# A change to a kernel

A Trainium2 kernel in Tile. Each change is traced through the code before it is run; then its result is given, and at the end why.

## The inputs

From the reference program:

~~~python
D_MODEL = 1024
BATCH = 1
SEQ = 128
DEPTH = 2
DEC_BATCH = 1
DEC_SEQ = 256
PAST_LEN = 128
GRID_W = 64
HEAD_DIM = 128
A_HEADS = 4
A_DK = 128
A_DV = 128
SHORT_CONV = 5
DELTA_CHUNK = 64
B_Q_HEADS = 4
B_KV_HEADS = 2
WINDOW = 128
ATTN_BLOCK = 128
C_HEADS = 4
C_DK = 128
C_DV = 256
GATE_RANK = 16
GATE_NORM = 16.0
GLA_CHUNK = 16
D_FF = 2816
ROPE_THETA = 10000.0
EPS = 1e-6
N_MOD = 9
N_EVEN = (DEPTH + 1) // 2
N_ODD = DEPTH // 2
EVEN_SIZES = (2 * A_HEADS * A_DK + A_HEADS * A_DV, A_HEADS * A_DV, 2 * A_HEADS, 2 * A_HEADS,
              B_Q_HEADS * HEAD_DIM, B_KV_HEADS * HEAD_DIM, B_KV_HEADS * HEAD_DIM)
EVEN_IN = sum(EVEN_SIZES)
EVEN_MIX = A_HEADS * A_DV + B_Q_HEADS * HEAD_DIM
ODD_SIZES = (C_HEADS * C_DK, C_HEADS * C_DK, C_HEADS * C_DV, C_HEADS * C_DV, 2 * GATE_RANK)
ODD_IN = sum(ODD_SIZES)
ODD_MIX = C_HEADS * C_DV
F32 = jnp.float32
kernel_name = 'hybrid_diffusion_deltanet_swa_gla_step'
~~~

The reference program's inputs, by name, type and shape:

~~~text
x_prompt: float32 [1, 128, 1024]
x_sample: float32 [1, 256, 1024]
state_delta: float32 [1, 1, 2, 4, 128, 128]
cache_k: float32 [1, 1, 128, 2, 128]
cache_v: float32 [1, 1, 128, 2, 128]
state_gla: float32 [1, 1, 2, 4, 128, 256]
c: float32 [1, 1024]
c_ctx: float32 [1024]
norm_g: float32 [2, 3, 1024]
ada_w: float32 [2, 1024, 9216]
ada_b: float32 [2, 9216]
ffn_w_gu: float32 [2, 2, 1024, 5632]
ffn_w_down: float32 [2, 2, 2816, 1024]
even_w_in: float32 [1, 1024, 3088]
even_conv: float32 [1, 5, 1536]
even_a_log: float32 [1, 2, 4]
even_dt_bias: float32 [1, 2, 4]
even_onorm: float32 [1, 128]
even_sink: float32 [1, 4]
even_w_out: float32 [1, 1024, 1024]
odd_w_in: float32 [1, 1024, 3104]
odd_w_gate: float32 [1, 2, 16, 512]
odd_gate_bias: float32 [1, 2, 512]
odd_onorm: float32 [1, 256]
odd_w_out: float32 [1, 1024, 1024]
final_g: float32 [1024]
~~~

## The kernel

This version passes the check below. Parts that the changes do not touch are left out, as marked.

~~~python
from contextlib import ExitStack
from itertools import chain
import concourse.bass as bass
import concourse.tile as tile
from concourse import mybir
from concourse._compat import with_exitstack
F32 = mybir.dt.float32
F32R = mybir.dt.float32r
BF16 = mybir.dt.bfloat16
U32 = mybir.dt.uint32
AF = mybir.ActivationFunctionType
ALU = mybir.AluOpType
AX = mybir.AxisListType
PSUM = bass.MemoryType.PSUM
D = 1024
KD = 8
NP = 128
NS = 256
T = NP + NS
TC = T + 2
NF = 22
EPS = 1e-6
STREAMS = ((0, 0, NP), (1, NP, T))
class Net:
    def __init__(self, ctx, tc, a):
        self.ctx, self.tc, self.nc, self.a = ctx, tc, tc.nc, a
        pool = lambda name, bufs, **kw: ctx.enter_context(tc.tile_pool(name=name, bufs=bufs, **kw))
        self.const = pool("const", 1)
        self.ring = pool("ring", 3)
        self.adar = pool("adar", 2)
        self.keep = pool("keep", 1)
        self.dram = pool("dram", 1, space=bass.MemoryType.DRAM)
        self.small = pool("small", 2)
        self.tmp = pool("tmp", 2)
        self.acc = pool("acc", 3, space=PSUM)
        self.ps = pool("ps", 4, space=PSUM)
        self.pa = pool("pa", 1, space=PSUM)
        self.n = 0
        self.setup()
    def name(self, s):
        self.n += 1
        return f"{s}{self.n}"
    def setup(self):
        nc, a = self.nc, self.a
        self.x = self.keep.tile([128, KD, T], F32, tag="x", name="x")
        self.hh = self.keep.tile([128, KD, TC], F32R, name="hh")
        self.hl = self.keep.tile([128, KD, TC], F32R, name="hl")
        self.mod = self.keep.tile([128, 144, 2], F32, name="mod")
        self.ssum = self.keep.tile([128, T], F32, name="ssum")
        self.rb = self.keep.tile([128, TC], F32, name="rb")
        cond = self.const.tile([128, KD, 2], F32, name="cond")
        nc.sync.dma_start(cond, a["cond"])
        self.cs = self.const.tile([128, KD, 32], F32, name="cs")
        nc.vector.memset(self.cs, 0.0)
        nc.scalar.activation(self.cs[:, :, 0:2], cond, AF.Silu)
        self.vec = self.const.tile([128, 7, KD], F32, name="vec")
        nc.sync.dma_start(self.vec, a["vec"])
        self.adab = self.const.tile([128, 144], F32, name="adab")
        nc.sync.dma_start(self.adab, a["adab"])
        self.ident = self.const.tile([128, 128], F32, name="ident")
        nc.sync.dma_start(self.ident, a["ident"])
        self.ones = self.const.tile([128, 128], F32, name="ones")
        nc.vector.memset(self.ones, 1.0)
        nc.vector.memset(self.rb[:, T:TC], 1.0)
    def spill(self):
        self.xd = self.dram.tile([128, KD, T], F32, tag="xd", name=self.name("xd"))
        for k in range(0, KD, 4):
            self.nc.sync.dma_start(self.xd[:, k:k + 4], self.x[:, k:k + 4])
        return self.keep.tile([128, KD * T], F32, tag="x", name=self.name("hold"))
    def unspill(self):
        self.x = self.keep.tile([128, KD, T], F32, tag="x", name=self.name("x"))
        for k in range(0, KD, 2):
            self.nc.sync.dma_start(self.x[:, k:k + 2], self.xd[:, k:k + 2])
    def ada(self, c, pool=None):
        nc = self.nc
        ps = self.pa.tile([128, 512], F32, tag="pa", name=self.name("ada"))
        for k in range(KD):
            for gg in range(2):
                w = (pool or self.adar).tile([128, 1024], F32, tag="aw", name=self.name("aw"))
                nc.sync.dma_start(w, self.a["adaw"][c, k, gg])
                for g in range(2):
                    lo = 64 * gg + 32 * g
                    nc.tensor.matmul(ps[lo:lo + 32], self.cs[:, k, :], w[:, 512 * g:512 * g + 512],
                                     start=k == 0, stop=k == KD - 1)
            if k < KD - 1:
                yield
        sb = self.adar.tile([128, 1024], F32, tag="aw", name=self.name("adasb"))[:, 0:512]
        nc.scalar.copy(sb, ps)
        pt = self.pa.tile([128, 512], F32, tag="pa", name=self.name("adat"))
        for t in range(4):
            nc.tensor.transpose(pt[:, 128 * t:128 * t + 128], sb[:, 128 * t:128 * t + 128], self.ident)
        sl = slice(16 * c, 16 * c + 16)
        nc.vector.tensor_tensor(
            self.mod[:, sl, :].rearrange("p (g t) s -> p g t s", g=4),
            pt.rearrange("p (t g s) -> p g t s", t=4, g=4)[:, :, :, 0:2],
            self.adab[:, sl].rearrange("p (g t) -> p g t", g=4).unsqueeze(3).to_broadcast([128, 4, 4, 2]), op=ALU.add)
        yield
    def m(self, l, i):
        i = KD * (9 * l + i)
        return self.mod[:, i:i + KD, :]
    def split_w(self, src, n, to=None):
        nc = self.nc
        w = self.ring.tile([128, 1024], F32, tag="w", bufs=3, name=self.name("w"))
        nc.sync.dma_start(w[:, 0:n], src)
        wh, wl = to or [self.ring.tile([128, 1024], F32R, tag=t, bufs=2, name=self.name(t)) for t in ("wh", "wl")]
        nc.scalar.copy(wh[:, 0:n], w[:, 0:n])
        nc.vector.tensor_tensor(wl[:, 0:n], w[:, 0:n], wh[:, 0:n].bitcast(F32), op=ALU.subtract)
        return wh, wl
    def split(self, hi, lo, src):
        self.nc.scalar.copy(hi, src)
        self.nc.vector.tensor_tensor(lo, src, hi.bitcast(F32), op=ALU.subtract)
    def products(self, out, w, xh, xl, nk, m, first, last, k0=0):
        wh, wl = w
        for k in range(nk):
            sl = slice(k * m, k * m + m)
            for i, (s, mv) in enumerate(((wl, xh), (wh, xl), (wh, xh))):
                self.nc.tensor.matmul(out, s[:, sl], mv[:, k0 + k], start=first and k == 0 and i == 0,
                                      stop=last and k == nk - 1 and i == 2)
    def proj(self, src, m=128):
        w = src if isinstance(src, tuple) else self.split_w(src, KD * m)
        p = self.acc.tile([128, 512], F32, tag="acc", name=self.name("acc"))
        self.products(p[0:m, 0:TC], w, self.hh, self.hl, KD, m, True, True)
        return p[0:m, 0:TC]
    def scaled(self, p, t=None):
        if t is None:
            t = self.tmp.tile([128, TC], F32, tag="tg", name=self.name("tg"))
        m = p.shape[0]
        self.nc.vector.tensor_tensor(t[0:m], p, self.rb[0:m], op=ALU.mult)
        return t
    def proj_to(self, dst, src):
        t = self.scaled(self.proj(src))
        for s, lo, hi in STREAMS:
            self.nc.scalar.activation(dst[:, lo:hi], t[:, lo:hi], AF.Identity, bias=t[:, T + s:T + s + 1])
    def bank(self, tag="ps"):
        if tag == "pa":
            return self.pa.tile([128, 512], F32, tag="pa", name=self.name("pa"))
        if tag == "acc":
            return self.acc.tile([128, 512], F32, tag="acc", name=self.name("acc"))
        return self.ps.tile([128, 512], F32, tag=tag, name=self.name(tag))
    def out_proj(self, src, mh, ml, gate, after=None, early={}):
        for mm in range(4):
            w = early.get(mm) or self.split_w(src[mm], 1024)
            for i in range(2):
                p = self.bank("acc")
                wi = tuple(t[:, 512 * i:512 * i + 512] for t in w)
                self.products(p[:, 0:T], wi, mh, ml, 4, 128, True, True)
                self.residual(p, 2 * mm + i, gate)
                if after:
                    after(2 * mm + i)
    def begin_norm(self, l, i, shift, scale):
        nc = self.nc
        self.gs = self.small.tile([128, KD, 2], F32, tag="gs", name=self.name("gs"))
        nc.vector.scalar_tensor_tensor(self.gs, self.m(l, scale), 1.0,
                                       self.vec[:, 3 * l + i, :].unsqueeze(2).to_broadcast([128, KD, 2]),
                                       op0=ALU.add, op1=ALU.mult)
        self.split(self.hh[:, :, T:TC], self.hl[:, :, T:TC], self.m(l, shift))
    def norm_tile(self, k, square=True):
        nc = self.nc
        for s, lo, hi in STREAMS:
            nc.scalar.activation(self.hh[:, k, lo:hi], self.x[:, k, lo:hi], AF.Copy, scale=self.gs[:, k, s:s + 1])
        for s, lo, hi in STREAMS:
            nc.vector.scalar_tensor_tensor(self.hl[:, k, lo:hi], self.x[:, k, lo:hi], self.gs[:, k, s:s + 1],
                                           self.hh[:, k, lo:hi].bitcast(F32), op0=ALU.mult, op1=ALU.subtract)
        if square:
            self.square_tile(k)
    def rsqrt(self, v):
        nc = self.nc
        shape = list(v.shape)
        r = self.small.tile(shape, F32, tag="rsq_r", name=self.name("rsq"))
        t = self.small.tile(shape, F32, tag="rsq_t", name=self.name("rsq"))
        nc.scalar.activation(t, v, AF.Sqrt)
        nc.vector.reciprocal(r, t)
        nc.vector.tensor_tensor(t, r, r, op=ALU.mult)
        nc.vector.tensor_tensor(t, t, v, op=ALU.mult)
        nc.vector.tensor_scalar(t, t, -0.5, 1.5, op0=ALU.mult, op1=ALU.add)
        nc.vector.tensor_tensor(r, r, t, op=ALU.mult)
        return r
    def square_tile(self, k):
        nc = self.nc
        if k == 0:
            nc.scalar.activation(self.ssum, self.x[:, k], AF.Square)
            return
        sq = self.tmp.tile([128, T], F32, tag="sq", name=self.name("sq"))
        nc.scalar.activation(sq, self.x[:, k], AF.Square)
        if k < KD - 1:
            nc.vector.tensor_tensor(self.ssum, self.ssum, sq, op=ALU.add)
        else:
            self.sq = sq
    def end_norm(self):
        nc = self.nc
        p = self.ps.tile([128, 512], F32, tag="ps", name=self.name("ss"))
        for b in range(3):
            for i, q in enumerate((self.ssum, self.sq)):
                nc.tensor.matmul(p[:, b:b + 1], q[:, 128 * b:128 * b + 128], self.ones[:, 0:1], start=i == 0, stop=i == 1)
        v = self.small.tile([128, 3], F32, tag="sv", name=self.name("sv"))
        nc.vector.tensor_scalar(v, p[:, 0:3], 1.0 / D, EPS, op0=ALU.mult, op1=ALU.add)
        rs = self.rsqrt(v)
        dg = self.tmp.tile([128, 3, 128], F32, tag="sq", name=self.name("dg"))
        for b in range(3):
            nc.vector.tensor_scalar(dg[:, b], self.ident, rs[:, b:b + 1], None, op0=ALU.mult)
        p = self.ps.tile([128, 512], F32, tag="ps", name=self.name("rb"))
        nc.tensor.matmul(p[:, 0:T], self.ones, dg, start=True, stop=True)
        nc.scalar.copy(self.rb[:, 0:T], p[:, 0:T])
    def residual(self, p, k, gate, y_only=False):
        nc = self.nc
        for s, lo, hi in STREAMS:
            nc.vector.scalar_tensor_tensor(self.x[:, k, lo:hi], p[:, lo:hi], gate[:, k, s:s + 1],
                                           self.x[:, k, lo:hi], op0=ALU.mult, op1=ALU.add)
    def ffn(self, f, l, gate, after, side=iter(())):
        nc = self.nc
        hg = self.small.tile([128, KD, 2], F32, tag="hg", name=self.name("hg"))
        with self.tc.tile_pool(name=self.name("ffn"), bufs=1) as pool:
            ah = pool.tile([128, NF // 2, T], F32R, name=self.name("ah"))
            al = pool.tile([128, NF // 2, T], F32R, name=self.name("al"))
            work = lambda tag, n: pool.tile([128, n], F32, tag=tag, bufs=2, name=self.name(tag))
            for half in range(2):
                for jj in range(NF // 2):
                    j = half * (NF // 2) + jj
                    pg = self.proj(self.a["wgu"][f, 2 * j])
                    tg = self.scaled(pg)
                    sg = work("sg", T)
                    for s, lo, hi in STREAMS:
                        nc.scalar.activation(sg[:, lo:hi], tg[:, lo:hi], AF.Silu, bias=tg[:, T + s:T + s + 1])
                    pu = self.proj(self.a["wgu"][f, 2 * j + 1])
                    tu = self.scaled(pu, work("tu", TC))
                    a32 = work("a32", T)
                    for s, lo, hi in STREAMS:
                        nc.vector.scalar_tensor_tensor(a32[:, lo:hi], tu[:, lo:hi], tu[:, T + s:T + s + 1],
                                                       sg[:, lo:hi], op0=ALU.add, op1=ALU.mult)
                    self.split(ah[:, jj], al[:, jj], a32)
                    next(side, None)
                if half == 0:
                    nc.vector.tensor_scalar(hg, self.m(l, gate), 0.5, None, op0=ALU.mult)
                else:
                    after(None)
                for m in range(KD):
                    p = self.acc.tile([128, 512], F32, tag="acc", name=self.name("acc"))
                    for c0, c1 in ((0, 6), (6, 11)):
                        w = self.split_w(self.a["wdn"][f, half, m, :, c0:c1], (c1 - c0) * 128)
                        self.products(p[:, 0:T], w, ah, al, c1 - c0, 128, c0 == 0, c1 == 11, k0=c0)
                    self.residual(p, m, hg)
                    next(side, None)
                    if half == 1:
                        after(m)
    def norm_after(self, l, i, shift, scale):
        def f(m):
            if m is None:
                self.begin_norm(l, i, shift, scale)
            else:
                self.norm_tile(m)
                if m == KD - 1:
                    self.end_norm()
        return f
class Even:
    def __init__(self, n, o, late, after):
        self.n, self.o, self.late = n, o, late
        self.nc, self.a = n.nc, n.a
        self.after = after
    def t(self, shape, tag, bufs=1, dt=F32):
        return self.pool.tile(shape, dt, tag=tag, bufs=bufs, name=self.n.name(tag))
    def tl(self, shape, tag, bufs, dt=F32):
        return self.late.tile(shape, dt, tag=tag, bufs=bufs, name=self.n.name(tag))
    def weights(self):
        self.early = {}
        for j, tag, bufs in ((0, "LA", 6), (1, "LA", 6), (2, "LA", 6), (8, "XT", 2), (9, "BR", 2)):
            to = tuple(self.tl([128, 1024], tag, bufs, F32R) for _ in range(2))
            self.early[j] = self.n.split_w(self.a["evw"][j], 1024, to=to)
            yield
    def run(self, side):
        with self.n.tc.tile_pool(name="even", bufs=1) as self.pool:
            self.steps(side)
    def steps(self, side):
        n, a = self.n, self.a
# ... lines 274 to 288 left out
        self.attention_inputs(1)
        for d, b in ((0, 1), (1, 2), (0, 2), (1, 1)):
            self.group(d, b)
        on = [self.normed(b) for b in range(3)]
        self.attention(0)
        self.attention(1)
        gate = n.m(0, 5)
        n.unspill()
        n.out_proj(a["evo"][1], self.mh, self.ml, gate)
        self.mh = self.t([128, 4, T], "mh", dt=F32R)
        self.ml = self.t([128, 4, T], "ml", dt=F32R)
        n.nc.scalar.activation(self.gate, self.gate, AF.Silu)
        for b in range(3):
            self.merge(b, on[b])
        for _ in side:
            pass
        self.after(None)
        n.out_proj(a["evo"][0], self.mh, self.ml, gate, self.after)
    def load(self):
        n, nc, a = self.n, self.nc, self.a
# ... lines 309 to 314 left out
        nc.sync.dma_start(self.tri, a["tri"])
        self.lev = self.t([128, 2, 2, 128], "lev", dt=BF16)
        nc.sync.dma_start(self.lev, a["lev"])
        self.bd = self.t([128, 128], "bd", dt=BF16)
        nc.sync.dma_start(self.bd, a["bd"])
        self.cm = self.t([128, 5, 16], "cm")
        nc.sync.dma_start(self.cm, a["cm"])
        row = [self.t([128, 12, 128], "mh"), self.t([128, 4, 128], "ml")]
        nc.sync.dma_start(row[0], a["row"][:, 0:12])
        nc.sync.dma_start(row[1], a["row"][:, 12:16])
# ... lines 325 to 327 left out
    def project(self, blocks):
# ... lines 329 to 336 left out
        for j in blocks:
            t = n.scaled(n.proj(self.early.get(j) or a["evw"][j]))
            c = self.qk[:, j // 2, j % 2] if j < 8 else self.v[:, j - 8]
            for s, lo, hi in STREAMS:
                nc.scalar.activation(c[:, lo + 2 + 2 * s:hi + 2 + 2 * s], t[:, lo:hi], AF.Identity,
                                     bias=t[:, T + s:T + s + 1])
            if j < 8:
                self.conv(j)
    def conv(self, j):
        n, nc = self.n, self.nc
        c = self.qk[:, j // 2, j % 2] if j < 8 else self.v[:, j - 8]
        r = n.tmp.tile([128, TC], F32, tag="xg", name=n.name("cv"))
        nc.scalar.activation(r, c[:, 0:TC], AF.Copy, scale=self.convw[:, j, 0:1])
        for i in range(1, 5):
            nc.vector.scalar_tensor_tensor(r, c[:, i:i + TC], self.convw[:, j, i:i + 1], r, op0=ALU.mult, op1=ALU.add)
        nc.scalar.activation(c[:, 0:TC], r, AF.Silu)
    def write_strength(self):
        n, nc, a = self.n, self.nc, self.a
        t = n.scaled(n.proj(a["evba"], 16))
        ba = n.tmp.tile([16, T], F32, tag="sq", name=n.name("ba"))
        for s, lo, hi in STREAMS:
            nc.scalar.activation(ba[:, lo:hi], t[0:16, lo:hi], AF.Identity, bias=t[0:16, T + s:T + s + 1])
        p = n.bank()
        for b in range(3):
            nc.tensor.transpose(p[:, 16 * b:16 * b + 16], ba[:, 128 * b:128 * b + 128], n.ident[0:16, 0:16])
        self.ba = self.t([128, 3, 16], "ban")
        nc.vector.tensor_copy(self.ba, p[:, 0:48].rearrange("p (b c) -> p b c", b=3))
    def scalars(self):
        n, nc = self.n, self.nc
        sc = lambda name: self.t([128, 3, 8], name)
        bc = lambda v: v.unsqueeze(1).to_broadcast([128, 3, 8])
        V = nc.vector
        beta = sc("beta")
        nc.scalar.activation(beta, self.ba[:, :, 0:8], AF.Exp, scale=-1.0)
        V.tensor_scalar(beta, beta, 1.0, None, op0=ALU.add)
        V.reciprocal(beta, beta)
        x = sc("gx")
        V.tensor_tensor(x, self.ba[:, :, 8:16], bc(self.dtb), op=ALU.add)
        e = sc("ge")
        nc.scalar.activation(e, x, AF.Abs)
        nc.scalar.activation(e, e, AF.Exp, scale=-1.0)
        y = sc("gy")
        V.tensor_scalar(y, e, 2.0, None, op0=ALU.add)
        V.reciprocal(y, y)
        V.tensor_tensor(y, y, e, op=ALU.mult)
        y2 = sc("gy2")
        V.tensor_tensor(y2, y, y, op=ALU.mult)
        p = sc("gp")
        V.tensor_scalar(p, y2, 1.0 / 17, None, op0=ALU.mult)
        for i in range(15, 1, -2):
            V.scalar_tensor_tensor(p, p, 1.0 / i, y2, op0=ALU.add, op1=ALU.mult)
        V.scalar_tensor_tensor(p, p, 1.0, y, op0=ALU.add, op1=ALU.mult)
        V.tensor_scalar(x, x, 0.0, None, op0=ALU.max)
        V.scalar_tensor_tensor(p, p, 2.0, x, op0=ALU.mult, op1=ALU.add)
        ea = self.t([128, 8], "ea")
        nc.scalar.activation(ea, self.alog, AF.Exp)
        g = self.g = sc("g")
        V.scalar_tensor_tensor(g, p, -1.0, bc(ea), op0=ALU.mult, op1=ALU.mult)
        ps = n.bank()
        for d in range(2):
            nc.tensor.matmul(ps[:, 12 * d:12 * d + 12], self.tri[:, d], g[:, :, 4 * d:4 * d + 4], start=True, stop=True)
        nc.tensor.matmul(ps[:, 24:48], n.ones, g.rearrange("p b c -> p (b c)"), start=True, stop=True)
        gc = self.gc = sc("gc")
        V.tensor_copy(gc.rearrange("p b (d h) -> p d b h", d=2),
                      ps[:, 0:24].rearrange("p (d b h) -> p d b h", d=2, b=3))
        ngc = self.ngc = sc("ngc")
        V.tensor_scalar(ngc, gc, -1.0, None, op0=ALU.mult)
        gt = sc("gt")
        V.tensor_copy(gt, ps[:, 24:48].rearrange("p (b c) -> p b c", b=3))
        egc, self.ekd, self.egt = sc("egc"), sc("ekd"), sc("egt")
        self.egc = egc
        V.tensor_tensor(self.ekd, gt, gc, op=ALU.subtract)
        nc.scalar.activation(self.ekd, self.ekd, AF.Exp)
        nc.scalar.activation(egc, gc, AF.Exp)
        nc.scalar.activation(self.egt, gt, AF.Exp)
        ps = n.bank()
        for h in range(4):
            for z in range(2):
                sq = n.tmp.tile([128, TC], F32, tag="xg", name=n.name("sqk"))
                nc.scalar.activation(sq, self.qk[:, h, z, 0:TC], AF.Square)
                for b in range(3):
                    i = z * 12 + b * 4 + h
                    nc.tensor.matmul(ps[:, i:i + 1], sq[:, self.col(b)], n.ones[:, 0:1], start=True, stop=True)
        r2 = self.t([128, 24], "r2")
        V.tensor_scalar(r2, ps[:, 0:24], EPS, None, op0=ALU.add)
        self.qeps = self.t([128, 3, 4], "qeps")
        V.tensor_scalar(self.qeps.rearrange("p b h -> p (b h)"), r2[:, 12:24], 128 * EPS, None, op0=ALU.mult)
        r1 = n.rsqrt(r2[:, 0:12])
        V.tensor_tensor(r2[:, 0:12], r1, r1, op=ALU.mult)
        self.br, self.br2, self.nbe = sc("br"), sc("br2"), sc("nbe")
        hb = lambda v: v.rearrange("p (b h) -> p b h", b=3).unsqueeze(2).to_broadcast([128, 3, 2, 4])
        dd = lambda v: v.rearrange("p b (d h) -> p b d h", d=2)
        V.tensor_tensor(dd(self.br), dd(beta), hb(r1), op=ALU.mult)
        V.tensor_tensor(dd(self.br2), dd(beta), hb(r2[:, 0:12]), op=ALU.mult)
        V.scalar_tensor_tensor(self.nbe, self.br2, -1.0, egc, op0=ALU.mult, op1=ALU.mult)
    def col(self, b):
        lo = (0, 130, 258)[b]
        return slice(lo, lo + 128)
    def prepare(self, b):
        n, nc = self.n, self.nc
        V = nc.vector
# ... lines 438 to 441 left out
        for hp in range(2):
            p = n.bank()
            for i in range(2):
                h = 2 * hp + i
                nc.tensor.matmul(p[:, 256 * i:256 * i + 256], self.qk[:, h, 0, c], self.qk[:, h, :, c],
                                 start=True, stop=True)
            pk.append(p.rearrange("p (h z c) -> p h z c", h=2, z=2))
        for d in range(2):
            gr = n.bank().rearrange("p (h c) -> p h c", h=4)
            for h in range(4):
                nc.tensor.matmul(gr[:, h], self.g[:, b, 4 * d + h:4 * d + h + 1].to_broadcast([128, 128]),
                                 self.tri[:, d], start=True, stop=True)
            LA = self.tl([128, 2, 4, 128], "LA", 6)
            L, A = self.L[d, b], self.A[d, b] = LA[:, 0], LA[:, 1]
# ... lines 456 to 464 left out
    def solve(self):
        n, nc = self.n, self.nc
        V = nc.vector
        Lc = self.t([128, 2, 12, 16], "asc", bufs=2)
        X = self.X16 = self.t([128, 2, 12, 16], "X16")
        V.tensor_copy(X.rearrange("p d m c -> p (d m) c"), self.cm[:, 4].unsqueeze(1).to_broadcast([128, 24, 16]))
        for d in range(2):
            c32 = n.tmp.tile([128, 12, 32], F32, tag="xg", name=n.name("c32"))
# ... lines 473 to 476 left out
            hi = n.tmp.tile([128, 12, 16], F32, tag="sq", name=n.name("hi"))
# ... lines 478 to 481 left out
        def span(t, k, w):
            lo = k if w == 1 else 0
            return bass.AP(t.tensor, t.offset + lo, [list(t.ap[0]), [192 + 15 - k - lo, 2], [16, 12],
                                                     [0 if w == 1 else 1, k + 1]])
        for k in range(15):
# ... lines 487 to 493 left out
            u = n.tmp.tile([128, 2, 12, 16], F32, tag="sq", name=n.name("u"))
# ... lines 495 to 497 left out
    def group(self, d, b):
        n, nc = self.n, self.nc
        V = nc.vector
        c = self.col(b)
        L, A = self.L[d, b], self.A[d, b]
        bank4 = lambda: n.bank().rearrange("p (h c) -> p h c", h=4)
        four = lambda v: v.unsqueeze(1).to_broadcast([128, 4, 128])
        XX = self.tl([128, 2, 4, 128], "XT", 2)
        X, XT = XX[:, 0], XX[:, 1]
        BR = self.tl([128, 2, 4, 128], "BR", 2)
        B, R = BR[:, 0], BR[:, 1]
# ... lines 509 to 529 left out
        first, last = slice(0, 64), slice(64, 128)
# ... lines 531 to 545 left out
        S = self.S[:, d]
        if b:
# ... lines 548 to 550 left out
            for h in range(4):
                V.scalar_tensor_tensor(R[:, h], p[:, h], self.nbe[:, b, 4 * d + h:4 * d + h + 1], R[:, h],
                                       op0=ALU.mult, op1=ALU.add)
        p = bank4()
        for h in range(4):
            nc.tensor.matmul(p[:, h], XT[:, h], R[:, h], start=True, stop=True)
        W = self.t([128, 4, 128], "W", bufs=2)
        nc.scalar.copy(W, p)
        p = bank4()
        for h in range(4):
            nc.tensor.matmul(p[:, h], A[:, h], W[:, h], start=True, stop=True)
        o = self.ob.get(b)
        if o is None:
            o = self.ob[b] = self.t([128, 4, 128], f"ob{b}")
            nc.scalar.copy(o, p)
        else:
            V.tensor_tensor(o, p, o, op=ALU.add)
        if b:
            p = bank4()
            for h in range(4):
                nc.tensor.matmul(p[:, h], self.qk[:, h, 1, c], S[:, h], start=True, stop=True)
            for h in range(4):
                V.scalar_tensor_tensor(o[:, h], p[:, h], self.egc[:, b, 4 * d + h:4 * d + h + 1], o[:, h],
                                       op0=ALU.mult, op1=ALU.add)
        if b == 0 or b == 1 + d:
            p = bank4()
# ... lines 577 to 579 left out
            for h in range(4):
                nc.scalar.activation(kd[:, h], p[:, h], AF.Copy, scale=self.ekd[:, b, 4 * d + h:4 * d + h + 1])
            p = bank4()
            for h in range(4):
                nc.tensor.matmul(p[:, h], kd[:, h], W[:, h], start=True, stop=True)
            if b:
                for h in range(4):
                    V.scalar_tensor_tensor(S[:, h], S[:, h], self.egt[:, b, 4 * d + h:4 * d + h + 1], p[:, h],
                                           op0=ALU.mult, op1=ALU.add)
            else:
                so = B
                nc.scalar.copy(so, p)
                nc.sync.dma_start(self.o["sdel"][d], so)
    def normed(self, b):
        n, nc = self.n, self.nc
        o = self.ob[b]
        ss = self.t([128, 4], "oss", bufs=2)
        junk = self.t([128, 128], "junk")
        for h in range(4):
            nc.scalar.activation(junk, o[:, h], AF.Square, accum_out=ss[:, h:h + 1])
        nc.vector.scalar_tensor_tensor(ss, ss, 1.0 / 128, self.qeps[:, b], op0=ALU.mult, op1=ALU.add)
        r = n.rsqrt(ss)
        for h in range(4):
            nc.vector.tensor_scalar(o[:, h], o[:, h], r[:, h:h + 1], None, op0=ALU.mult)
        return o
    def attention_inputs(self, g):
        n, nc, a = self.n, self.nc, self.a
        V = nc.vector
        if g == 0:
# ... lines 609 to 612 left out
            nc.sync.dma_start(self.perm, a["perm"])
            self.am = self.t([128, 2, 384], "am", dt=BF16)
            nc.sync.dma_start(self.am, a["am"])
            self.ck = self.t([128, 2, 128], "ck")
# ... lines 617 to 625 left out
        vT = n.tmp.tile([128, T], F32, tag="xg", name=n.name("avT"))
        n.proj_to(vT, a["evw"][13 + 4 * g])
        p = n.bank("acc")
        for b in range(3):
            nc.tensor.transpose(p[:, 128 * b:128 * b + 128], vT[:, 128 * b:128 * b + 128], n.ident)
# ... lines 631 to 638 left out
        for dst, src in ((kr, kT[:, NP:T]), (qr[:, 0], qT[:, 0, NP:T]), (qr[:, 1], qT[:, 1, NP:T])):
            p = n.bank("acc")
            nc.tensor.matmul(p[:, 0:NS], self.perm, src, start=True, stop=True)
            rs = n.tmp.tile([128, NS], F32, tag="xg", name=n.name("rs"))
            V.tensor_tensor(rs, p[:, 0:NS], self.rope[:, 1], op=ALU.mult)
# ... lines 644 to 646 left out
    def attention(self, g):
        n, nc = self.n, self.nc
        V = nc.vector
# ... lines 650 to 653 left out
        scale = 128 ** -0.5
        for b in range(3):
            tok = slice(128 * b, 128 * b + 128)
            for i in range(2):
# ... lines 658 to 662 left out
                P = self.t([128, 384], "asc", bufs=2)
# ... lines 664 to 684 left out
                PT = self.t([128, 384], "aPT", bufs=2)
# ... lines 686 to 689 left out
    def gates(self):
        n, nc, a = self.n, self.nc, self.a
        self.gate = self.t([128, 4, T], "gate")
        for h in range(4):
            n.proj_to(self.gate[:, h], a["evw"][20 + h])
    def merge(self, b, on):
        n, nc = self.n, self.nc
        p = n.bank().rearrange("p (h c) -> p h c", h=4)
        tok = slice(128 * b, 128 * b + 128)
        for h in range(4):
            nc.tensor.transpose(p[:, h], on[:, h], n.ident)
        m = self.t([128, 4, 128], "W", bufs=2)
        nc.vector.scalar_tensor_tensor(m, p, self.onorm, self.gate[:, :, tok], op0=ALU.mult, op1=ALU.mult)
        n.split(self.mh[:, :, tok], self.ml[:, :, tok], m)
class Odd:
    def __init__(self, n, o, late, after):
        self.n, self.o, self.late = n, o, late
        self.nc, self.a = n.nc, n.a
        self.after = after
    def t(self, shape, tag, bufs=1, dt=F32):
        return self.pool.tile(shape, dt, tag=tag, bufs=bufs, name=self.n.name(tag))
    def tl(self, shape, tag, dt=F32):
        return self.late.tile(shape, dt, tag=tag, bufs=1, name=self.n.name(tag))
    def weights(self):
        self.early = {}
        halves = [t[:, 1024 * i:1024 * i + 1024] for tag, k in (("Q", 2), ("S1", 2), ("vn", 3), ("mhl", 3))
                  for t in [self.tl([128, 1024 * k], tag, F32R)] for i in range(k)]
        for j in range(len(halves) // 2):
            self.early[j] = self.n.split_w(self.a["odw"][j], 1024, to=(halves[2 * j], halves[2 * j + 1]))
            yield
    def run(self, side):
        with self.n.tc.tile_pool(name="odd", bufs=1) as self.pool:
            self.steps(side)
    def steps(self, side):
        n = self.n
        self.load()
# ... lines 726 to 733 left out
        for _ in scores:
            pass
        gate = n.m(1, 5)
        self.operands(1)
        for _ in side:
# ... lines 739 to 745 left out
        n.out_proj(self.a["odo"][1], self.mh[1], self.ml[1], gate, self.after, early)
    def operands(self, half):
        if half == 0:
            m = self.tl([128, 2, 4, T], "mhl", F32R)
            self.mh, self.ml = [m[:, 0]], [m[:, 1]]
        else:
            self.mh.append(self.t([128, 4, T], "G0", dt=F32R))
            self.ml.append(self.t([128, 4, T], "G1", dt=F32R))
        g = self.gate[half]
        self.nc.scalar.activation(g, g, AF.Silu)
        for b in range(3):
            self.output(half, b)
    def load(self):
        n, nc, a = self.n, self.nc, self.a
        self.tri = self.t([128, 2, 128], "tri")
        nc.sync.dma_start(self.tri, a["tri"])
        self.pair = self.t([128, 6, 32], "pair", dt=U32)
        nc.sync.dma_start(self.pair, a["pair"])
        self.onorm = self.t([128, 2], "onorm")
        nc.sync.dma_start(self.onorm, a["odn"])
        self.S = self.t([128, 2, 4, 256], "S")
        nc.sync.dma_start(self.S, a["sgla"])
    def decays(self):
# ... lines 769 to 774 left out
        for s, lo, hi in STREAMS:
# ... lines 776 to 783 left out
        for d, b in groups:
# ... lines 785 to 788 left out
            if b == 0:
                E = self.t([128, 3, 512], "D", bufs=2)
# ... lines 791 to 806 left out
    def project(self):
        n, a = self.n, self.a
        self.kq = self.t([128, 2, 4, T], "kq")
        self.k, self.q = self.kq[:, 0], self.kq[:, 1]
        for j in range(8):
            n.proj_to(self.kq[:, j % 2, j // 2], self.early.get(j) or a["odw"][j])
    def scores(self, half):
        n, nc = self.n, self.nc
        V = nc.vector
        if half == 0:
            self.A = self.t([128, 3, 4, 128], "A")
        W = 2 * T
# ... lines 819 to 826 left out
        def diag(ZK, ZQ):
            pv = n.bank()[:, 0:192].rearrange("p (m c) -> p m c", m=6)
            for h in range(2):
                for b in range(3):
                    for z in range(4):
                        lo = T * h + 128 * b + 32 * z
                        nc.tensor.matmul(pv[32 * z:32 * z + 32, 3 * h + b], ZK[:, lo:lo + 32], ZQ[:, lo:lo + 32],
                                         start=True, stop=True)
            return pv
        for li, s in enumerate((64, 32, 16, 8, 4, 2, 1)):
            m = W // (2 * s)
            E = self.t([128, 2, W], "D", bufs=2)
            DK, DQ = E[:, 0], E[:, 1]
# ... lines 840 to 847 left out
            else:
                nc.scalar.activation(DQ, DQ, AF.Exp, scale=1.0 / 16)
                V.tensor_tensor(DQ, DQ, q, op=ALU.mult)
                DK = k
# ... lines 852 to 871 left out
    def values(self, side):
        n, nc, a = self.n, self.nc, self.a
        self.vn = self.tl([128, 3, 1024], "vn")
        for j in range(8):
            vT = n.tmp.tile([128, T], F32, tag="xg", name=n.name("vT"))
            n.proj_to(vT, a["odw"][8 + j])
            p = n.bank("acc")
            for b in range(3):
                nc.tensor.transpose(p[:, 128 * b:128 * b + 128], vT[:, 128 * b:128 * b + 128], n.ident)
            nc.scalar.copy(self.vn[:, :, 128 * j:128 * j + 128], p[:, 0:T].rearrange("p (b c) -> p b c", b=3))
            next(side, None)
    def states(self):
        n, nc = self.n, self.nc
        V = nc.vector
        S = self.S
        self.Q = self.tl([128, 4, 2, 2, 128], "Q")
        for d in range(2):
            Q = self.Q[:, :, d]
# ... lines 890 to 894 left out
        for d, b in ((0, 0), (1, 0), (0, 1), (1, 2)):
            tok = slice(128 * b, 128 * b + 128)
            K = self.t([128, 4, 128], "u", bufs=2)
# ... lines 898 to 904 left out
            KN = self.t([128, 4, 128], "KN", bufs=2)
            nc.scalar.copy(KN, p)
            for hp in range(2):
# ... lines 908 to 916 left out
                else:
                    so = self.t([128, 2, 256], "u", bufs=2)
                    nc.scalar.copy(so, p)
                    nc.sync.dma_start(self.o["sgla"][d, :, 2 * hp:2 * hp + 2], so)
    def gates(self, half, side):
        n, nc, a = self.n, self.nc, self.a
        if half == 0:
            self.gate = [self.t([128, 4, T], tag) for tag in ("gate", "gate1")]
        for j in range(4):
            n.proj_to(self.gate[half][:, j], a["odw"][16 + 4 * half + j])
            next(side, None)
    def output(self, half, b):
        n, nc = self.n, self.nc
        V = nc.vector
# ... lines 931 to 946 left out
        for i in range(2):
            nc.scalar.activation(o[:, i], p[:, i], AF.Copy, scale=r[:, i:i + 1])
        p = n.bank().rearrange("p (e i c) -> p e i c", e=2, i=2)
        for i in range(2):
# ... lines 951 to 953 left out
        mv = m.rearrange("p (i e) c -> p e i c", e=2)
        gv = self.gate[half][:, :, tok].rearrange("p (i e) c -> p e i c", e=2)
        for e in range(2):
            V.scalar_tensor_tensor(mv[:, e], p[:, e], self.onorm[:, e:e + 1], gv[:, e], op0=ALU.mult, op1=ALU.mult)
        n.split(self.mh[half][:, :, tok], self.ml[half][:, :, tok], m)
@with_exitstack
def tile_kernel(ctx: ExitStack, tc: tile.TileContext, a: dict, o: dict, stop=None):
    nc = tc.nc
    n = Net(ctx, tc, a)
    def dump():
        nc.sync.dma_start(o["dbg"], n.x)
    for k in range(0, KD, 4):
        nc.sync.dma_start(n.x[:, k:k + 4], a["x"][:, k:k + 4])
    for k in range(KD):
        n.square_tile(k)
    n.end_norm()
    with tc.tile_pool(name="start", bufs=14) as start:
        for c in {"even": range(3), "odd": (0, 5, 6, 7)}.get(stop, (0,)):
            for _ in n.ada(c, start):
                pass
    n.begin_norm(0, *((1, 3, 4) if stop == "even" else (0, 0, 1)))
    for k in range(KD):
        n.norm_tile(k, square=False)
    if stop == "odd":
        n.begin_norm(1, 1, 3, 4)
        for k in range(KD):
            n.norm_tile(k, square=False)
        with tc.tile_pool(name="odd_late", bufs=1) as late:
            odd = Odd(n, o, late, n.norm_after(1, 2, 6, 7))
            for _ in odd.weights():
                pass
            odd.run(n.ada(8))
        return dump()
    ada = lambda *cs: chain(*(n.ada(c) for c in cs))
    with tc.tile_pool(name="even_late", bufs=1) as late:
        even = Even(n, o, late, n.norm_after(0, 2, 6, 7))
        if stop != "even":
            n.ffn(0, 0, 2, n.norm_after(0, 1, 3, 4), chain(ada(1, 2), even.weights()))
            if stop == "ffn1":
                return dump()
        else:
            for _ in even.weights():
                pass
        even.run(ada(3, 4))
    if stop in ("even", "l0m"):
        return dump()
    n.ffn(1, 0, 8, n.norm_after(1, 0, 0, 1), ada(5))
    with tc.tile_pool(name="odd_late", bufs=1) as late:
        odd = Odd(n, o, late, n.norm_after(1, 2, 6, 7))
        n.ffn(2, 1, 2, n.norm_after(1, 1, 3, 4), chain(ada(6, 7), odd.weights()))
        odd.run(ada(8))
    n.ffn(3, 1, 8, lambda m: None if m is None else n.square_tile(m))
    n.end_norm()
    for k in range(KD):
        y = n.tmp.tile([128, T], F32, tag="xg", name=n.name("y"))
        nc.vector.scalar_tensor_tensor(y, n.x[:, k], n.vec[:, 6, k:k + 1], n.rb[:, 0:T], op0=ALU.mult, op1=ALU.mult)
        nc.sync.dma_start(o["y"][:, k], y)
def constants():
    import numpy as np
    f32 = np.float32
    a = {}
    p, c = np.meshgrid(np.arange(128), np.arange(128), indexing="ij")
    a["ident"] = np.eye(128, dtype=f32)
    a["tri"] = np.stack([p <= c, p >= c], axis=1).astype(f32)
    bf16 = mybir.dt.np(BF16)
    up = [(p // (2 * s) == c // (2 * s)) & (p // s % 2 == 0) & (c // s % 2 == 1) for s in (16, 32)]
    up = np.stack(up, axis=0)
    a["lev"] = np.stack([up.transpose(1, 0, 2), up.transpose(2, 0, 1)], axis=1).astype(bf16)
    a["bd"] = (p // 16 == c // 16).astype(bf16)
    r16, c16 = p[:, 0:16] % 16, c[:, 0:16]
    low = p[:, 0:16] % 32 < 16
    a["cm"] = np.stack([(c16 < r16) & low, (c16 < r16) & ~low, (c16 > r16) & low, (c16 > r16) & ~low, c16 == r16],
                       axis=1).astype(f32)
    a["row"] = ((p // 16 == c // 16)[:, None, :] & ((p % 16)[:, 0:1, None] == np.arange(16)[None, :, None])).astype(f32)
    am = np.zeros((128, 2, 384), f32)
    am[:, 0, 128:256] = np.where(c <= p, 0, -1e30)
    am[:, 1, 0:128] = np.where(c >= p, 0, -1e30)
    a["am"] = am.astype(bf16)
    j, i = p[:, 0:32] % 32, c[:, 0:32]
    a["pair"] = np.stack([(j // (2 * s) == i // (2 * s)) & (j // s != i // s) for s in (16, 8, 4, 2, 1)]
                         + [j == i], axis=1).astype(np.uint32)
    t = np.arange(NS)
    inv = (f32(10000.0) ** (-np.arange(32, dtype=f32) / f32(32))).astype(f32)
    ch = np.arange(128)
    pos = np.where((ch < 64)[:, None], (t // 64)[None, :], (t % 64)[None, :]).astype(f32)
    ang = (pos * inv[ch % 32][:, None]).astype(f32)
    sign = np.where(ch % 64 < 32, -1, 1).astype(f32)[:, None]
    a["rope"] = np.stack([np.cos(ang), np.sin(ang) * sign], axis=1).astype(f32)
    a["perm"] = (p == (c ^ 32)).astype(f32)
    return a
def layouts(i):
    import numpy as np
# ... lines 1046 to 1049 left out
    a["cond"] = f(np.stack([i["c_ctx"].reshape(D), i["c"].reshape(D)], axis=-1).reshape(KD, 128, 2).transpose(1, 0, 2))
    vec = np.concatenate([i["norm_g"].reshape(6, D), i["final_g"].reshape(1, D)], axis=0)
    a["vec"] = f(vec.reshape(7, KD, 128).transpose(2, 0, 1))
    a["adab"] = f(i["ada_b"].reshape(144, 128).T)
    a["adaw"] = f(i["ada_w"].transpose(1, 0, 2).reshape(KD, 128, 9, 2, 1024).transpose(2, 0, 3, 1, 4))
    a.update(constants())
    a["wgu"] = f(i["ffn_w_gu"].reshape(4, KD, 128, 2, NF, 128).transpose(0, 4, 3, 2, 1, 5)).reshape(4, 2 * NF, 128, KD * 128)
# ... lines 1057 to 1092 left out
_OUTS = {"y": (128, KD, T), "sdel": (2, 128, 4, 128), "ck": (2, 128, 128), "cv": (2, 128, 128), "sgla": (2, 128, 4, 256)}
def kernel(**inputs):
# ... lines 1095 to 1100 left out
    for name, v in data.items():
        arrays[f"in_{name}_dram"] = _np.ascontiguousarray(v)
        a[name] = nc.dram_tensor(f"in_{name}_dram", v.shape, mybir.dt.from_np(v.dtype), kind="ExternalInput").ap()
    for name, shape in _OUTS.items():
        o[name] = nc.dram_tensor(f"out_{name}_dram", shape, F32, kind="ExternalOutput").ap()
# ... lines 1106 to 1117 left out
~~~

## The check

Each version is built for the chip and then run in the instruction-level simulator with its race detector on. The run must end, and the outputs must be finite and agree with the reference within bounds. A version can fail by a data race, a semaphore race, a deadlock, NaN or inf, wrong values, a read of memory that it has not written, or a refusal by the build. The simulator fills memory that was never written with NaN and refuses most reads of bytes that still belong to an earlier tile. Tile gives a tile its slot at its first write; tiles of one tag take their slots in the order in which the code first writes them, while other ready work may be reordered; a deadlock over slots is found when the kernel is built.

## Change 1, to the kernel above

~~~diff
--- before.py
+++ after.py
@@ -53,6 +53,10 @@
         self.cs = self.const.tile([128, KD, 32], F32, name="cs")
         nc.vector.memset(self.cs, 0.0)
         nc.scalar.activation(self.cs[:, :, 0:2], cond, AF.Silu)
+        self.pick = self.const.tile([128, 2, 32], F32, name="pick")
+        nc.vector.memset(self.pick, 0.0)
+        for s in range(2):
+            nc.vector.memset(self.pick[:, s, s:s + 1], 1.0)
         self.vec = self.const.tile([128, 7, KD], F32, name="vec")
         nc.sync.dma_start(self.vec, a["vec"])
         self.adab = self.const.tile([128, 144], F32, name="adab")
@@ -84,6 +88,10 @@
                                      start=k == 0, stop=k == KD - 1)
             if k < KD - 1:
                 yield
+        self.ada_end(c, ps)
+        yield
+    def ada_end(self, c, ps):
+        nc = self.nc
         sb = self.adar.tile([128, 1024], F32, tag="aw", name=self.name("adasb"))[:, 0:512]
         nc.scalar.copy(sb, ps)
         pt = self.pa.tile([128, 512], F32, tag="pa", name=self.name("adat"))
@@ -94,6 +102,26 @@
             self.mod[:, sl, :].rearrange("p (g t) s -> p g t s", g=4),
             pt.rearrange("p (t g s) -> p g t s", t=4, g=4)[:, :, :, 0:2],
             self.adab[:, sl].rearrange("p (g t) -> p g t", g=4).unsqueeze(3).to_broadcast([128, 4, 4, 2]), op=ALU.add)
+    def ada_rows(self, c, pool):
+        nc = self.nc
+        acc = [pool.tile([128, 2048], F32, tag=f"acc{s}", bufs=1, name=self.name("acc")) for s in range(2)]
+        for k in range(KD):
+            for gg in range(2):
+                w = self.adar.tile([128, 1024], F32, tag="aw", name=self.name("aw"))
+                nc.sync.dma_start(w, self.a["adaw"][c, k, gg])
+                for s in range(2):
+                    t, cs = acc[s][:, 1024 * gg:1024 * gg + 1024], self.cs[:, k, s:s + 1]
+                    if k == 0:
+                        nc.vector.tensor_scalar(t, w, cs, None, op0=ALU.mult)
+                    else:
+                        nc.vector.scalar_tensor_tensor(t, w, cs, t, op0=ALU.mult, op1=ALU.add)
+                    yield
+        ps = self.pa.tile([128, 512], F32, tag="pa", name=self.name("ada"))
+        for s in range(2):
+            for g in range(4):
+                nc.tensor.matmul(ps[32 * g:32 * g + 32], self.pick[:, s], acc[s][:, 512 * g:512 * g + 512],
+                                 start=s == 0, stop=s == 1)
+        self.ada_end(c, ps)
         yield
     def m(self, l, i):
         i = KD * (9 * l + i)
@@ -108,7 +136,7 @@
         return wh, wl
     def split(self, hi, lo, src):
         self.nc.scalar.copy(hi, src)
-        self.nc.vector.tensor_tensor(lo, src, hi.bitcast(F32), op=ALU.subtract)
+        return self.nc.vector.tensor_tensor(lo, src, hi.bitcast(F32), op=ALU.subtract)
     def products(self, out, w, xh, xl, nk, m, first, last, k0=0):
         wh, wl = w
         for k in range(nk):
@@ -186,7 +214,10 @@
             nc.vector.tensor_tensor(self.ssum, self.ssum, sq, op=ALU.add)
         else:
             self.sq = sq
-    def end_norm(self):
+    def preload(self, func):
+        t = self.small.tile([128, 1], F32, tag="pre", name=self.name("pre"))
+        self.nc.scalar.activation(t, self.ones[:, 0:1], func)
+    def end_norm(self, last=False):
         nc = self.nc
         p = self.ps.tile([128, 512], F32, tag="ps", name=self.name("ss"))
         for b in range(3):
@@ -200,19 +231,23 @@
             nc.vector.tensor_scalar(dg[:, b], self.ident, rs[:, b:b + 1], None, op0=ALU.mult)
         p = self.ps.tile([128, 512], F32, tag="ps", name=self.name("rb"))
         nc.tensor.matmul(p[:, 0:T], self.ones, dg, start=True, stop=True)
+        if last:
+            return p[:, 0:T]
         nc.scalar.copy(self.rb[:, 0:T], p[:, 0:T])
     def residual(self, p, k, gate, y_only=False):
         nc = self.nc
         for s, lo, hi in STREAMS:
-            nc.vector.scalar_tensor_tensor(self.x[:, k, lo:hi], p[:, lo:hi], gate[:, k, s:s + 1],
-                                           self.x[:, k, lo:hi], op0=ALU.mult, op1=ALU.add)
-    def ffn(self, f, l, gate, after, side=iter(())):
+            i = nc.vector.scalar_tensor_tensor(self.x[:, k, lo:hi], p[:, lo:hi], gate[:, k, s:s + 1],
+                                               self.x[:, k, lo:hi], op0=ALU.mult, op1=ALU.add)
+        return i
+    def ffn(self, f, l, gate, after, side=iter(()), rows=None, skip=0):
         nc = self.nc
         hg = self.small.tile([128, KD, 2], F32, tag="hg", name=self.name("hg"))
         with self.tc.tile_pool(name=self.name("ffn"), bufs=1) as pool:
             ah = pool.tile([128, NF // 2, T], F32R, name=self.name("ah"))
             al = pool.tile([128, NF // 2, T], F32R, name=self.name("al"))
             work = lambda tag, n: pool.tile([128, n], F32, tag=tag, bufs=2, name=self.name(tag))
+            rows = iter(()) if rows is None else chain(range(skip), self.ada_rows(rows, pool))
             for half in range(2):
                 for jj in range(NF // 2):
                     j = half * (NF // 2) + jj
@@ -227,8 +262,11 @@
                     for s, lo, hi in STREAMS:
                         nc.vector.scalar_tensor_tensor(a32[:, lo:hi], tu[:, lo:hi], tu[:, T + s:T + s + 1],
                                                        sg[:, lo:hi], op0=ALU.add, op1=ALU.mult)
-                    self.split(ah[:, jj], al[:, jj], a32)
+                    last = self.split(ah[:, jj], al[:, jj], a32)
                     next(side, None)
+                    with self.tc.issue_after(last.ins):
+                        for _ in range(2):
+                            next(rows, None)
                 if half == 0:
                     nc.vector.tensor_scalar(hg, self.m(l, gate), 0.5, None, op0=ALU.mult)
                 else:
@@ -238,7 +276,10 @@
                     for c0, c1 in ((0, 6), (6, 11)):
                         w = self.split_w(self.a["wdn"][f, half, m, :, c0:c1], (c1 - c0) * 128)
                         self.products(p[:, 0:T], w, ah, al, c1 - c0, 128, c0 == 0, c1 == 11, k0=c0)
-                    self.residual(p, m, hg)
+                    last = self.residual(p, m, hg)
+                    if half == 0:
+                        with self.tc.issue_after(last.ins):
+                            next(rows, None)
                     next(side, None)
                     if half == 1:
                         after(m)
@@ -295,8 +336,8 @@
         gate = n.m(0, 5)
         n.unspill()
         n.out_proj(a["evo"][1], self.mh, self.ml, gate)
-        self.mh = self.t([128, 4, T], "mh", dt=F32R)
-        self.ml = self.t([128, 4, T], "ml", dt=F32R)
+        self.mh = self.t([128, 4, T], "mh2", dt=F32R)
+        self.ml = self.t([128, 4, T], "v", dt=F32R)
         n.nc.scalar.activation(self.gate, self.gate, AF.Silu)
         for b in range(3):
             self.merge(b, on[b])
@@ -401,9 +442,9 @@
                       ps[:, 0:24].rearrange("p (d b h) -> p d b h", d=2, b=3))
         ngc = self.ngc = sc("ngc")
         V.tensor_scalar(ngc, gc, -1.0, None, op0=ALU.mult)
-        gt = sc("gt")
+        gt = sc("ge")
         V.tensor_copy(gt, ps[:, 24:48].rearrange("p (b c) -> p b c", b=3))
-        egc, self.ekd, self.egt = sc("egc"), sc("ekd"), sc("egt")
+        egc, self.ekd, self.egt = sc("gx"), sc("gy"), sc("gy2")
         self.egc = egc
         V.tensor_tensor(self.ekd, gt, gc, op=ALU.subtract)
         nc.scalar.activation(self.ekd, self.ekd, AF.Exp)
@@ -594,7 +635,7 @@
         n, nc = self.n, self.nc
         o = self.ob[b]
         ss = self.t([128, 4], "oss", bufs=2)
-        junk = self.t([128, 128], "junk")
+        junk = n.tmp.tile([128, 128], F32, tag="sq", name=n.name("junk"))
         for h in range(4):
             nc.scalar.activation(junk, o[:, h], AF.Square, accum_out=ss[:, h:h + 1])
         nc.vector.scalar_tensor_tensor(ss, ss, 1.0 / 128, self.qeps[:, b], op0=ALU.mult, op1=ALU.add)
@@ -997,17 +1038,23 @@
         even.run(ada(3, 4))
     if stop in ("even", "l0m"):
         return dump()
-    n.ffn(1, 0, 8, n.norm_after(1, 0, 0, 1), ada(5))
+    n.ffn(1, 0, 8, n.norm_after(1, 0, 0, 1), chain(range(18), ada(6)), rows=5)
     with tc.tile_pool(name="odd_late", bufs=1) as late:
         odd = Odd(n, o, late, n.norm_after(1, 2, 6, 7))
-        n.ffn(2, 1, 2, n.norm_after(1, 1, 3, 4), chain(ada(6, 7), odd.weights()))
+        n.ffn(2, 1, 2, n.norm_after(1, 1, 3, 4), chain(range(6), odd.weights()), 7)
         odd.run(ada(8))
-    n.ffn(3, 1, 8, lambda m: None if m is None else n.square_tile(m))
-    n.end_norm()
-    for k in range(KD):
-        y = n.tmp.tile([128, T], F32, tag="xg", name=n.name("y"))
-        nc.vector.scalar_tensor_tensor(y, n.x[:, k], n.vec[:, 6, k:k + 1], n.rb[:, 0:T], op0=ALU.mult, op1=ALU.mult)
-        nc.sync.dma_start(o["y"][:, k], y)
+    def final(m):
+        if m is None:
+            n.preload(AF.Sqrt)
+        else:
+            n.square_tile(m)
+            nc.scalar.activation(n.x[:, m], n.x[:, m], AF.Copy, scale=n.vec[:, 6, m:m + 1])
+    n.ffn(3, 1, 8, final)
+    rb = n.end_norm(last=True)
+    for k in range(0, KD, 2):
+        y = n.x[:, k:k + 2]
+        nc.vector.tensor_tensor(y, y, rb.unsqueeze(1).to_broadcast([128, 2, T]), op=ALU.mult)
+        nc.sync.dma_start(o["y"][:, k:k + 2], y)
 def constants():
     import numpy as np
     f32 = np.float32
~~~

### Trace

1. Hunks in order.
   - `setup`: new const tile `pick` [128,2,32], zeroed, then column s of slice s set to 1.
   - `ada` is split: its tail becomes `ada_end(c, ps)`, with `sb` (tag `aw`) and `pt` (tag `pa`).
   - `ada_rows`: `acc0`/`acc1` [128,2048] in the ffn pool, weights through tag `aw`, a final `ps` from tag `pa`, then `ada_end`.
   - `split` and `residual` return their last instruction.
   - `preload`, and `end_norm(last)` returning PSUM columns 0:384.
   - `ffn`: new arguments `rows` and `skip`, and `next(rows)` under `issue_after`.
   - Even: tags `mh2` and `v` for the second operands; scalars reuse `ge`, `gx`, `gy`, `gy2`; `junk` moves to `sq`.
   - Top level: `ffn(1)` gets side `chain(range(18), ada(6))` and rows=5; `ffn(2)` gets side `chain(range(6), odd.weights())` and rows=7; the tail scales `x` in place.

2. `pick`. The memset covers all 64 columns, and two more set [:,0,0] and [:,1,1]. As stationary [128,32] its product sums acc[s] over partitions into row s of a 32-row quadrant. With `start=s == 0` and `stop=s == 1`, each quadrant g has its own group of two; the page on PSUM in the Trainium skill says the clearing region is bank × written quadrants, so quadrant 1's start leaves quadrant 0 alone. Rows 2..31 get zeros. The columns 512g..512g+511 match the old `lo = 64*gg + 32*g` layout (gg=0 gives rows 0 and 32, gg=1 gives 64 and 96). Values agree.

3. `acc`. Is any half read before it is written? At k=0, gg=0 writes 0:1024 and gg=1 writes 1024:2048 for both s; k=1 onward accumulates. `cs[:, k, s:s+1]` is an fp32 per-partition scalar. All 2048 columns exist before the matmuls. Closed.

4. Yield count of `ada_rows`: 8·2·2 = 32 yields in the loop, so the 33rd `next` makes `ps`, the matmuls and `ada_end`. Calls in `ffn`: half 0 jj gives 2·11 = 22, half 0 m gives 8 (total 30). Half 1 jj=0 gives 31 and 32; jj=1 gives 33. All run before `after(None)` of half 1.

5. Are the modulation rows in time? Chunk c covers indices 2c and 2c+1. `begin_norm(1,0,0,1)` needs 9 and 10, chunks 4 and 5; chunk 4 is from `even.run(ada(3, 4))`, chunk 5 is traced at half 1 jj=1. `ffn(2)` gate index 11 is chunk 5. `begin_norm(1,1,3,4)` needs 12 and 13, chunk 6, from `ffn(1)`'s side. Chunk 7 (index 14, `n.m(1, 5)`) comes from `ffn(2)` rows. In program order each is written before its reader.

6. Side count in `ffn(1)`. `next(side, None)` runs once per jj and once per m in both halves: 11 + 8 + 11 + 8 = 38. `range(18)` takes calls 1..18. Call 19 is half 0, m=7: `ada(6)` starts, takes `ps` from tag `pa` and writes k=0. Half 1 jj=0 is call 20 (k=1), jj=1 is call 21 (k=2), and so on to jj=6, call 26 (k=7 and `ada_end`).

7. Do the two uses of `pa` overlap? `self.pa = pool("pa", 1)` has one slot. At half 1 jj=1, `next(side)` emits `ada(6)` k=2, then `next(rows)` number 33 emits `ada_rows(5)`'s `ps = self.pa.tile(...)`. `ada(6)`'s `ps` was first written at call 19 and is read last by `nc.scalar.copy(sb, ps)` at call 26, five calls later in the code. So the second `pa` tile asks for the slot while the first still has k=3..7 and its copy ahead.

8. Could the scheduler let the later `ada(6)` matmuls pass the blocked ones? They need weights `w` of tag `aw` in `adar`, bufs=2. In code order the `aw` tiles around this point are: `ada(6)` k=2's two, then `sb` of `ada_end(5)`, then `ada(6)` k=3's two. Tiles of one tag are first written in code order, so the k=3 DMA into `aw` comes after the first write of that `sb`, `nc.scalar.copy(sb, ps)`. That copy reads the chunk-5 `ps`, which has no slot. The cycle is: chunk-5 `ps` waits for release of chunk-6 `ps`; its release waits for matmuls k=3..7; these wait for `aw` tiles behind chunk-5 `sb`; that `sb` waits for chunk-5 `ps`. Nothing in it depends on timing. The order is fixed by Python generators, so it is the same on every build.

9. Is there slack from the PSUM budget? `acc` 3 + `ps` 4 + `pa` 1 is 8 banks, all of them, and `bufs=1` on `pa` is not overridden in the calls. The suspicion stands.

10. `ffn(2)`: side holds only `odd.weights()`, which uses the ring and late tiles, not `pa` or `aw`. Rows 7 is then the only `pa` user there. `odd.run(ada(8))` starts later. No conflict at this place.

11. Space at `ffn(2)`, per partition: ring 28672, adar 8192, keep 41224, tmp 9248, const about 3200, ffn 33792 + 9232 + 16384, odd_late 40960, roughly 191 KB with the small pool included, well under 208 KiB. The even-pool total cannot be formed from the printed lines.

12. `issue_after(last.ins)` adds edges only on that instruction's engine, VectorE, from later-traced instructions to an earlier one; it forms no cycle by itself.

13. Scalars: `gt` in `ge` is written after `y = y*e`, the last read of `e`; `gx`, `gy`, `gy2` are reused after `p` has consumed x, y and y2. `beta` and `g` keep their own tags. Closed. The tag `v`: the last readers of `self.v` are in left-out lines of `group`; the printed `group` calls come before the new write.

14. Tail: `square_tile(m)` reads `x[:, m]` before the in-place Copy-scale, so the norm uses the unscaled value. `end_norm(last=True)` returns a PSUM bank; VectorE multiplies SBUF `y` by one PSUM input, which is legal, and tag `ps` has no later allocation. `preload` takes Sqrt of a one. Sound.

15. Weighing: the values, space and tail hold. The slot cycle in `ffn(1)` at half 1 jj=1 is certain and is found at build. The forecast is a deadlock over the `pa` slot and the `aw` order.

Verdict before the run: it deadlocks (chance of passing: 4 in 100).

### Result

The version deadlocked.

~~~text
DeadlockException: Deadlock detected!
Tile ada1265_7275 (needed by I-7276, InstMatmult from kernel.py::122) is waiting for a slot of tag 'pa' of pool 'pa' (bufs=1); all of that tag's slots are held by ada1233_7098.
Tile wh1478_8563 (needed by I-8565, InstTensorCopy from kernel.py::134) is waiting for a slot of tag 'wh' of pool 'ring' (bufs=2); all of that tag's slots are held by wh1463_8483, wh1469_8519.
Tile w1496_8675 (needed by I-8676, InstDMACopy from kernel.py::132) is waiting for a slot of tag 'w' of pool 'ring' (bufs=3); all of that tag's slots are held by w1477_8561, w1483_8597, w1490_8639.
If the tiles on a line above must be live at the same time, raise bufs= for their tag or give some of them another tag.
  line 1153, in kernel: with tile.TileContext(nc) as tc:
~~~

## Trying a fix

Steps 7 and 8 found this. `ada1265`, needed by I-7276, is the chunk-5 `ps`; `ada1233`, holding the only `pa` slot, is chunk 6's. The two `ring` lines are likely later work behind chunk 5. `range(18)` must grow until `ada(6)` starts after `ada_rows(5)` ends.

~~~diff
--- before.py
+++ after.py
@@ -1039,5 +1039,5 @@
     if stop in ("even", "l0m"):
         return dump()
-    n.ffn(1, 0, 8, n.norm_after(1, 0, 0, 1), chain(range(18), ada(6)), rows=5)
+    n.ffn(1, 0, 8, n.norm_after(1, 0, 0, 1), chain(range(21), ada(6)), rows=5)
     with tc.tile_pool(name="odd_late", bufs=1) as late:
         odd = Odd(n, o, late, n.norm_after(1, 2, 6, 7))
~~~

Rows end at their call 33, in half 1 `jj=1`, just after side call 21. `ada(6)` now takes calls 22 to 29, `jj=2` to `jj=9`, within 38. The `pa` tiles and `aw` sequences no longer interleave, and chunk 6 is ready before `ffn(2)`. In `ffn(2)`, rows end at call 40 of 52, before `ada(8)`. Left to chance are the left-out readers of `v`, which could show a hidden fault. Chance of passing: 88 in 100.

The patched version passed the check.

The run confirms that moving `ada(6)` past the end of `ada_rows(5)` cures the deadlock; the patched version was not run on a chip. It gives up the overlap of chunk 6's start with chunk 5's last rows. "`range(18)` must grow" is too strong: by the code's count, `range(13)` would end `ada(6)` at side call 21, just before the chunk-5 `ps`; no run tested that. The try's "call 40 of 52" for `ffn(2)` is also wrong: the 7 there is passed as `rows` and `skip` stays 0, so the rows end at call 33 of 52, in half 1 `jj=1`, which is still before `ada(8)`.

## Why change 1 failed

The rule is that one slot serves one live tile, and tiles of a tag are first written in code order. It comes from the stated check. The kernel before the change drew its `ada` chunks strictly one after another, with a single side iterator per phase, so no two accumulators were open at once.

On a chip. The build stops while the instructions are being ordered, so no program exists and nothing reaches a chip.

The trace in hindsight. Steps 4, 6 and 7 decided it, and their counts hold. Step 8's closing leg through `aw` is sound on the code-order rule, but the message does not name `aw`, so that leg stays likely. Step 13's clearance of tag `v` rested on left-out lines of `group`, and step 11 could not total the even pool. The patched version keeps the `v`, `mh2`, `gx`, `gy`, `gy2`, `junk` and in-place tail changes and passes, which settles those doubts for the check. No second fault showed.

To carry over. When two generators that share a `bufs=1` tag are interleaved by call counts, count the call at which each first writes its tile and the call at which the tile is last read, and see whether the two spans overlap. Where they do, ask whether the remaining uses of the first tile can run while the second waits for the slot; if they stand behind the second, for instance through the order of another tag as in step 8, the build deadlocks.
